# A change to a kernel

A Trainium2 kernel in Tile. Each change is traced through the code before it is run; then its result is given, and at the end why.

## The inputs

From the reference program:

~~~python
D_MODEL = 1024
BATCH = 1
SEQ = 512
DEPTH = 2
DA_HEADS = 4
DA_QK_DIM = 64
DA_V_DIM = 2 * DA_QK_DIM
DA_QK_WIDTH = DA_HEADS * 2 * DA_QK_DIM
DA_WIDTH = DA_HEADS * DA_V_DIM
ROPE_THETA = 500000.0
ROT_DIM = DA_QK_DIM // 4
Q_BLOCK = 128
HG_HEADS = 4
HG_K_DIM = 128
HG_V_DIM = 128
HG_K_WIDTH = HG_HEADS * HG_K_DIM
HG_V_WIDTH = HG_HEADS * HG_V_DIM
HG_CHUNK = 64
FFN_HIDDEN = -(-8 * D_MODEL // (3 * 256)) * 256
NORM_EPS = 1e-6
IN_SIZES = (DA_QK_WIDTH, DA_QK_WIDTH, DA_WIDTH,
            HG_K_WIDTH, HG_K_WIDTH, HG_K_WIDTH, HG_V_WIDTH, HG_V_WIDTH,
            D_MODEL, D_MODEL)
IN_WIDTH = sum(IN_SIZES)
DEPTH_2 = 1
N_Q_HEADS = 8
N_KV_HEADS = 2
HEAD_DIM = 64
Q_GROUP = N_Q_HEADS // N_KV_HEADS
ATTN_WIDTH = N_Q_HEADS * HEAD_DIM
KV_WIDTH = N_KV_HEADS * HEAD_DIM
WINDOW = 128
BLOCK = 128
N_BUCKETS = 32
MAX_DISTANCE = 128
NEG_INF = -1e30
SSM_WIDTH = D_MODEL // 2
SSM_GROUP = 16
SSM_GROUPS = SSM_WIDTH // SSM_GROUP
SSM_STATE = 64
DT_MIN = 1e-3
def setup_inputs(seed=0):
    out = dict(first_inputs(seed))
    for name, value in second_inputs(seed + 1).items():
        if name != "x":
            out[name + "_2"] = value
    return out
def setup_inputs(seed=0):
    import zlib
    import numpy as np
    out = dict(_drawn_inputs(seed))
    spreads = {}
    factors = {'da_norm': 3.727,
     'hg_norm': 6.02,
     'ffn_norm': 2.699,
     'sinks_2': 8.0,
     'lam_re_2': 64.0,
     'b_re_2': 3.062,
     'b_im_2': 3.071,
     'c_re_2': 3.086,
     'c_im_2': 3.091}
    for name, (base, spread) in spreads.items():
        noise = np.random.default_rng([zlib.crc32(name.encode()), seed]).standard_normal(out[name].shape)
        drawn = base * np.exp(spread * noise) if base else spread * noise
        out[name] = __import__('jax').numpy.asarray(drawn.astype(out[name].dtype))
    for name, factor in factors.items():
        out[name] = (out[name] * factor).astype(out[name].dtype)
    return out
~~~

## The kernel

This version passes the check below. Parts that the changes do not touch are left out, as marked.

~~~python
from contextlib import ExitStack
from itertools import chain
import math
import numpy as np
import concourse.bass as bass
import concourse.tile as tile
from concourse import mybir
from concourse._compat import with_exitstack
F32 = mybir.dt.float32
F32R = mybir.dt.float32r
I32 = mybir.dt.int32
U8 = mybir.dt.uint8
AF = mybir.ActivationFunctionType
ALU = mybir.AluOpType
AX = mybir.AxisListType
PSUM = bass.MemoryType.PSUM
D = 1024
S = 512
FH = 2816
EPS = 1e-6
# ... lines 21 to 58 left out
def model_kernel(ctx: ExitStack, tc: tile.TileContext, I, O, dbg=None):
    nc = tc.nc
    V, A, P, PE = nc.vector, nc.scalar, nc.gpsimd, nc.tensor
    def pool(stack, name, bufs=1, **kw):
# ... lines 63 to 69 left out
    xgp = pool(ctx, "xg")
# ... lines 71 to 78 left out
    def mm_ps():
        return mmp.tile([128, 512], F32, name="mm", tag="mm", bufs=3)
    def at_ps():
        return atp.tile([128, 512], F32, name="at", tag="at", bufs=2)
# ... lines 83 to 90 left out
    def mark(label):
        if dbg is not None and "_marks" in dbg:
            dbg["_marks"].append((label, int(nc.cur_bb.bb.instructions[-1].name.split("-")[1])))
    def dump(name, ap):
        if dbg is not None and name in dbg:
# ... lines 96 to 98 left out
    P.dma_start(out=prow0, in_=I["attn_norm"][0].rearrange("(a b) -> a b", b=128))
    A.dma_start(out=ident, in_=I["ident"])
# ... lines 101 to 107 left out
    V.tensor_scalar(out=ones, in0=ident, scalar1=0.0, scalar2=1.0, op0=ALU.mult, op1=ALU.add)
# ... lines 109 to 113 left out
    V.memset(eps2[:, 0:4], EPS * EPS)
    V.memset(eps2[:, 4:8], EPS)
# ... lines 116 to 122 left out
    def load_params(t0):
        nc.sync.dma_start(out=cf, in_=I["cf"])
        r0 = 0
        for name, n in PARAM_ROWS:
            ap = I[name]
# ... lines 128 to 131 left out
        da = I["da_lambda"]
        nc.sync.dma_start(out=lamt, in_=bass.AP(da.tensor, da.offset, [[0, 128], [64, 8], [1, 64]]))
        cmt = []
        for a, n, tag in ((0, 4, "hKT"), (4, 3, "hW1")):
            t = t0.tile([128, n, 128], I32, name=tag, tag=tag, bufs=1)
            nc.sync.dma_start(out=t, in_=I["cm"][:, a * 128:(a + n) * 128].rearrange("p (a b) -> p a b", b=128))
# ... lines 138 to 140 left out
    xg = xgp.tile([128, 8, 2, S], F32R, name="xg")
# ... lines 142 to 148 left out
    def x_store(m, src=None):
        A.dma_start(out=xd[:, m, :], in_=cur["x"][:, m, :] if src is None else src)
    def xs(k):
        return xg[:, k, 0, :], xg[:, k, 1, :]
    def col(name, i):
        return pcol[:, rows[name] + i:rows[name] + i + 1]
    def wsplit(raw, keep=None):
        n = raw.shape[1]
        p, nb = (wp, 6) if keep is None else (keep, 8)
        hi = p.tile([128, 512], F32R, name="whi", tag="whi", bufs=nb)
        lo = p.tile([128, 512], F32R, name="wlo", tag="wlo", bufs=nb)
        A.activation(out=hi[:, :n], in_=raw, func=AF.Copy)
        V.tensor_tensor(out=lo[:, :n], in0=raw, in1=hi[:, :n], op=ALU.subtract)
        return hi[:, :n], lo[:, :n]
    class WChunk:
        def __init__(self, W, k0, kn, c0, cn, loader=None, keep=None):
            self.raw = wp.tile([128, 1024], F32, name="wraw", tag="wraw", bufs=4)
            rv = self.raw[:, :kn * cn].rearrange("p (k c) -> p k c", c=cn)
            if loader is None:
                nc.sync.dma_start(out=rv, in_=W[k0 * 128:(k0 + kn) * 128, c0:c0 + cn].rearrange("(k p) c -> p k c", p=128))
            else:
                loader(rv)
            self.cn, self.n, self.parts, self.keep = cn, kn * cn, {}, keep
        def __call__(self, k, m):
            o = k * self.cn
            q = o // 512
            if q not in self.parts:
                self.parts[q] = wsplit(self.raw[:, q * 512:min(q * 512 + 512, self.n)], self.keep)
            o += m.start - q * 512
            return tuple(t[:, o:o + m.stop - m.start] for t in self.parts[q])
    def mm3(ps, ah, al, bh, bl, first, last):
        PE.matmul(out=ps, lhsT=ah, rhs=bh, start=first, stop=False)
        PE.matmul(out=ps, lhsT=ah, rhs=bl, start=False, stop=False)
        PE.matmul(out=ps, lhsT=al, rhs=bh, start=False, stop=last)
    def stack_split(src, dst):
        keys = dst.shape[1] == 4
        for c in range(2):
            own, other = slice(c * 64, c * 64 + 64), slice(64 - c * 64, 128 - c * 64)
            A.activation(out=dst[own, c, :], in_=src[own, :], func=AF.Copy)
            if keys:
                A.activation(out=dst[other, c, :], in_=src[own, :], func=AF.Copy)
                P.memset(dst[other, 2 + c, :].bitcast(F32), 0.0)
            V.tensor_tensor(out=dst[own, 2 + c, :] if keys else dst[other, c, :], in0=src[own, :], in1=dst[own, c, :],
                            op=ALU.subtract)
    def mm_stacked(pss, q, k):
        for c in range(2):
            PE.matmul(out=pss[c], lhsT=q[:, c, :], rhs=k[:, c, :], start=True, stop=False)
            PE.matmul(out=pss[c], lhsT=q[:, c, :], rhs=k[:, 2 + c, :], start=False, stop=True)
    def projA(W, c0, nm, xsf, K=8, kbase=0, loader=None, hooks=None):
        pss = [mm_ps() for _ in range(nm)]
        kc = 8 // nm
        for k0 in range(0, K, kc):
            kn = min(kc, K - k0)
            w = WChunk(W, kbase + k0, kn, c0, 128 * nm, loader and (lambda rv: loader(rv, k0, kn)))
            for ka in range(0, kn, 4 // nm):
                for m in range(nm):
                    for k in range(ka, min(kn, ka + 4 // nm)):
                        xh, xl = xsf(k0 + k)
                        wh, wl = w(k, slice(m * 128, (m + 1) * 128))
                        mm3(pss[m], wh, wl, xh, xl, k0 + k == 0, k0 + k == K - 1)
            if hooks is not None:
                next(hooks, None)
        return pss
    def projA3(specs, xsf, hooks=None):
        banks = [mm_ps(), mm_ps(), mm_ps(), at_ps(), at_ps(), hg_ps()]
        pss = [banks[0:2], [banks[2], banks[5]], banks[3:5]]
        for k0 in (0, 4):
            for (W, c0), ps in zip(specs, pss):
                w = WChunk(W, k0, 4, c0, 256)
                for ka in (0, 2):
                    for m in range(2):
                        for k in (ka, ka + 1):
                            xh, xl = xsf(k0 + k)
                            wh, wl = w(k, slice(m * 128, (m + 1) * 128))
                            mm3(ps[m], wh, wl, xh, xl, k0 + k == 0, k0 + k == 7)
                if hooks is not None:
                    next(hooks, None)
        return pss
    def rstd_cols(cps):
        n = cps.shape[1]
        c = stile([128, 4], "rc")[:, :n]
        V.tensor_scalar(out=c, in0=cps, scalar1=EPS, scalar2=None, op0=ALU.add)
        r = stile([128, 4], "rr")[:, :n]
        P.tensor_tensor(out=r, in0=c, in1=mhalf[:, :n], op=ALU.pow)
        return r
    def bcast_cols(r, tag="bc"):
# ... lines 235 to 239 left out
        bc = stile([128, 512], tag, bufs=1)[:, :n * 128]
        A.copy(out=bc, in_=bp)
        return bc
# ... lines 243 to 252 left out
    class Norm:
# ... lines 254 to 256 left out
        def on(self, m, x):
            sc = {} if self.pre is None else {"scale": self.pre[:, m:m + 1]}
# ... lines 259 to 265 left out
        def finish(self):
            self.cols = rstd_cols(sum_cols([self.ss], inv1024))
            yield
            self.bc = bcast_cols(self.cols)
            yield
    def split_gain(m, x, g):
        A.activation(out=xg[:, m, 0, :], in_=x, func=AF.Copy, scale=g)
        V.scalar_tensor_tensor(out=xg[:, m, 1, :], in0=x, scalar=g, in1=xg[:, m, 0, :], op0=ALU.mult, op1=ALU.subtract)
    class FirstNorm:
        def start(self, ah, va, vb, Win):
            self.xt = [ah.tile([128, 4, 512], F32, name="H4", tag="H4", bufs=2) for _ in range(2)]
            self.xm = [va[:, m, :] for m in range(4)] + [vb[:, m, :] for m in range(4)]
            self.ah, pre = ah, {}
            for q in range(4):
                nc.sync.dma_start(out=self.xt[q // 2][:, :, q % 2 * 256:q % 2 * 256 + 256],
                                  in_=I["x"][0, :, q * 256:q * 256 + 256].rearrange("(t p) c -> p t c", p=128))
                if q % 2 == 0:
                    pre[q] = WChunk(Win, q, 2, 1024, 512)
# ... lines 284 to 287 left out
            for _ in range(WARM):
# ... lines 289 to 292 left out
            for m in range(4):
                self.tile(m)
                if m % 2:
                    pre[0](m // 2, slice(0, 512))
            return pre
        def tile(self, m):
# ... lines 299 to 302 left out
            A.activation(out=xg[:, m, 0, :], in_=tp, func=AF.Copy, scale=g)
            V.scalar_tensor_tensor(out=xg[:, m, 1, :], in0=tp, scalar=g, in1=xg[:, m, 0, :],
# ... lines 305 to 308 left out
        def finish(self):
# ... lines 310 to 321 left out
            V.tensor_scalar(out=self.ms, in0=self.ms, scalar1=1.0 / 1024, scalar2=EPS, op0=ALU.mult, op1=ALU.add)
# ... lines 323 to 325 left out
            self.bc = bcast_cols(self.cols)
# ... lines 327 to 330 left out
        V.tensor_scalar(out=tmp, in0=ang, scalar1=1.0 / TWO_PI, scalar2=0.25 * shift, op0=ALU.mult, op1=ALU.add)
        V.tensor_scalar(out=tmp, in0=tmp, scalar1=MAGIC, scalar2=None, op0=ALU.add)
        V.tensor_scalar(out=tmp, in0=tmp, scalar1=-MAGIC, scalar2=None, op0=ALU.add)
        V.scalar_tensor_tensor(out=out, in0=tmp, scalar=-CW[0], in1=ang, op0=ALU.mult, op1=ALU.add)
        V.scalar_tensor_tensor(out=out, in0=tmp, scalar=-CW[1], in1=out, op0=ALU.mult, op1=ALU.add)
        V.scalar_tensor_tensor(out=out, in0=tmp, scalar=-CW[2], in1=out, op0=ALU.mult, op1=ALU.add)
        if shift:
            V.tensor_scalar(out=out, in0=out, scalar1=math.pi / 2, scalar2=None, op0=ALU.add)
        V.tensor_scalar(out=out, in0=out, scalar1=PI_LO, scalar2=-PI_LO, op0=ALU.min, op1=ALU.max)
# ... lines 340 to 346 left out
    def rope_tables(t0, ropeC, ropeS):
# ... lines 348 to 350 left out
        nc.sync.dma_start(out=pi, in_=I["positions"].to_broadcast([128, 512]))
        pf = t()
        V.tensor_copy(out=pf, in_=pi)
        V.tensor_scalar(out=pf, in0=pf, scalar1=fcol, scalar2=None, op0=ALU.mult)
# ... lines 355 to 357 left out
        V.tensor_scalar(out=ropeS, in0=ropeS, scalar1=sgn, scalar2=None, op0=ALU.mult)
        A.dma_start(out=roped[:, 0, :], in_=ropeC)
        A.dma_start(out=roped[:, 1, :], in_=ropeS)
    def small_tables(t0, lamt, cmt):
# ... lines 362 to 364 left out
        V.tensor_tensor(out=lpr, in0=lamt[:, 0::2, :], in1=lamt[:, 1::2, :], op=ALU.mult)
        lsum = stile([128, 4], "lsum", bufs=1)
        V.tensor_reduce(out=lsum, in_=lpr, axis=AX.X, op=ALU.add)
        P.tensor_tensor(out=lsum, in0=ecol[:, 0:4], in1=lsum, op=ALU.pow)
        V.tensor_tensor(out=fg, in0=pcol[:, rows["final_norm"]:rows["final_norm"] + 8],
                        in1=pcol[:, rows["norm_mix_pre_2"]:rows["norm_mix_pre_2"] + 8], op=ALU.mult)
        fn = pcol[:, rows["final_norm"]:rows["final_norm"] + 8]
        V.tensor_tensor(out=fgs, in0=fn, in1=fn, op=ALU.mult)
        V.tensor_scalar(out=fgs, in0=fgs, scalar1=EPS, scalar2=None, op0=ALU.add)
        half = stile([128, 8], "half", bufs=1)
        V.memset(half, 0.5)
        P.tensor_tensor(out=fgs, in0=fgs, in1=half, op=ALU.pow)
# ... lines 377 to 389 left out
        V.tensor_tensor(out=mx, in0=lg[:, :, 0, :], in1=lg[:, :, 1, :], op=ALU.max)
# ... lines 391 to 393 left out
        P.tensor_tensor(out=ex.rearrange("p a b c -> p (a b c)"), in0=ecol[:, 0:16],
                        in1=ex.rearrange("p a b c -> p (a b c)"), op=ALU.pow)
        yield
        den = sp.tile([128, 2, 4], F32, name="den")
        V.tensor_tensor(out=den, in0=ex[:, 0], in1=ex[:, 1], op=ALU.add)
        V.reciprocal(out=den, in_=den)
        for l in range(2):
            V.tensor_tensor(out=ex[:, l], in0=ex[:, l], in1=den, op=ALU.mult)
        V.tensor_tensor(out=lbc[:, 0], in0=ex[:, 0], in1=ex[:, 1], op=ALU.add)
        V.tensor_tensor(out=lbc[:, 0], in0=lbc[:, 0], in1=ex[:, 0], op=ALU.subtract)
        V.tensor_scalar(out=lbc[:, 1], in0=lbc[:, 0], scalar1=-1.0, scalar2=1.0, op0=ALU.mult, op1=ALU.add)
        yield
    def bias_table(sp):
        rb = stile([32, 8], "rb", bufs=1)
        P.dma_start(out=rb, in_=I["rel_bias_2"])
# ... lines 409 to 411 left out
        R = sp.tile([8, 384], F32, name="R")
        V.memset(R, NEG)
        V.tensor_copy(out=R[:, 128:256], in_=vp[0:8, 0:128])
        P.dma_start(out=Rd, in_=R)
        P.dma_start(out=Rx, in_=Rd.unsqueeze(1).to_broadcast([8, 128, 384]))
    def hl_split(src, dst):
        A.activation(out=dst[:, 0, :], in_=src, func=AF.Copy)
        V.tensor_tensor(out=dst[:, 1, :], in0=src, in1=dst[:, 0, :], op=ALU.subtract)
    def head_norm(out, gain, extra=None):
        ssq = stile([128, 4], "hss")
        for t in range(4):
            jk = stile([128, 128], "hjk")
            A.activation(out=jk, in_=out[:, t * 128:(t + 1) * 128], func=AF.Square, accum_out=ssq[:, t:t + 1])
        yield
        V.tensor_scalar(out=ssq, in0=ssq, scalar1=1.0 / 128, scalar2=EPS, op0=ALU.mult, op1=ALU.add)
        r = stile([128, 4], "rr")
        P.tensor_tensor(out=r, in0=ssq, in1=mhalf[:, 0:4], op=ALU.pow)
        yield
        ov = out.rearrange("p (a b) -> p a b", b=128)
        V.tensor_tensor(out=ov, in0=ov, in1=r.unsqueeze(2).to_broadcast([128, 4, 128]), op=ALU.mult)
# ... lines 432 to 435 left out
        if extra is None:
            A.activation(out=out, in_=tp, func=AF.Copy, scale=gain)
        else:
            V.scalar_tensor_tensor(out=out, in0=tp, scalar=gain, in1=extra, op0=ALU.mult, op1=ALU.mult)
        yield
    def gate(Wg, c0, p, tag, bufs, hooks=None):
        out = []
        for ps in projA(Wg, c0, 2, xs, hooks=hooks):
# ... lines 444 to 448 left out
    def gated(o, W, gA, loader=None, extra=iter(())):
        for mq in range(4):
            ya = projA(W, mq * 256, 2, lambda k: (o[:, k, 0, :], o[:, k, 1, :]), K=4,
                       loader=loader and (lambda rv, k0, kn: loader(rv, mq)))
            for j in range(2):
                g = gA[mq * 2 + j]
                V.tensor_tensor(out=g, in0=ya[j], in1=g, op=ALU.mult)
            next(extra, None)
    def gated_add(o, W, gA, gB, mrg, extra=iter(())):
        for mq in range(4):
            yb = projA(W, mq * 256, 2, lambda k: (o[:, k, 0, :], o[:, k, 1, :]), K=4)
            gb = gB(mq)
            for j in range(2):
                V.tensor_tensor(out=gb[j], in0=yb[j], in1=gb[j], op=ALU.mult)
                V.tensor_tensor(out=gb[j], in0=gb[j], in1=gA[mq * 2 + j], op=ALU.add)
                hl_split(gb[j], mrg[:, mq * 2 + j])
            next(extra, None)
    def attn_layer(l, nrm, xstack, setup=None):
        Win = I["w_in"][l]
        with ExitStack() as mst:
            with ExitStack() as st:
# ... lines 470 to 472 left out
                with ExitStack() as s2:
                    last = heads(l, Win, nrm, oA, oB, op_, pool(s2, "ah"))
                mp = pool(st, "mg")
                extra = iter(()) if setup is None else setup(mp)
                mark("gateA")
                gA = []
                for mq in range(4):
                    gA += gate(Win, 4096 + mq * 256, mp, "gA", 8, last)
                mark("w_a")
                oAs = mp.tile([128, 4, 2, 512], F32R, name="oAs", tag="oS")
                for h in range(4):
                    hl_split(oA[:, h, :], oAs[:, h])
                gated(oAs, I["w_a"][l], gA, extra=extra)
                mark("gateB")
                gB = []
                for mq in range(2):
                    gB.append(gate(Win, 5120 + mq * 256, mp, "gB", 4))
                    next(extra, None)
                mark("w_b")
                mrg = right_tile(mst, "mrg", [128, 8, 2, 512], F32R)
                oBs = mp.tile([128, 4, 2, 512], F32R, name="oBs", tag="oS")
                for h in range(4):
                    hl_split(oB[:, h, :], oBs[:, h])
                def gb(mq):
                    if mq < 2:
                        gB.append(gate(Win, 5120 + (mq + 2) * 256, mp, "gB", 4))
                    return gB[mq]
                gated_add(oBs, I["w_b"][l], gA, gb, mrg, extra)
                dump(f"oA{l}", oA)
                dump(f"oB{l}", oB)
            mark("w_o")
# ... lines 504 to 506 left out
            for mq in range(4):
                pss = projA(I["w_o"][l], mq * 256, 2, lambda k: (mrg[:, k, 0, :], mrg[:, k, 1, :]))
                for j in range(2):
                    m = mq * 2 + j
                    V.tensor_tensor(out=xT[:, m, :], in0=pss[j], in1=xT[:, m, :], op=ALU.add)
# ... lines 512 to 515 left out
    def heads(l, Win, nrm, oA, oB, op_, ah):
# ... lines 517 to 520 left out
        def projV(c0, dst, hooks=None, pre={}):
            banks = [mm_ps(), mm_ps(), mm_ps(), at_ps()]
            for k0 in range(0, 8, 2):
                w = pre.get(k0) or WChunk(Win, k0, 2, c0, 512)
                for k in range(2):
                    xh, xl = xs(k0 + k)
                    wh, wl = w(k, slice(0, 512))
                    for t in range(4):
                        ts_ = slice(t * 128, (t + 1) * 128)
                        mm3(banks[t], xh[:, ts_], xl[:, ts_], wh, wl, k0 + k == 0, k0 + k == 7)
                if hooks is not None:
                    next(hooks, None)
            rcol = nrm.cols
            for t in range(4):
                A.activation(out=dst[:, t, :], in_=banks[t], func=AF.Copy, scale=rcol[:, t:t + 1])
        def proj_rope(c0, tag):
            mark("proj_" + tag)
            ps = projA(Win, c0, 1, xs)[0]
# ... lines 539 to 544 left out
            dst = ah.tile([128, 2 if tag == "aq" else 4, 512], F32R, name=tag, tag=tag, bufs=2)
            stack_split(t1, dst)
            return dst
# ... lines 548 to 551 left out
        def proj_h(h, rest=None):
            mark(f"projH{h}")
# ... lines 554 to 572 left out
            ks = ah.tile([128, 512], F32, name="hks", tag="hks", bufs=1)
            V.tensor_tensor(out=ks, in0=H4[:, 0, :], in1=H4[:, 3, :], op=ALU.add)
            if rest is not None:
                rest()
                mark(f"projH{h}")
            dps = hg_ps()
            for b in range(4):
                sl = slice(b * 128, (b + 1) * 128)
                PE.matmul(out=dps[:, sl], lhsT=ks[:, sl], rhs=q[:, sl], start=True, stop=True)
# ... lines 582 to 588 left out
        def attn(h, q, k):
            o = mi_ps()
            for i in range(4):
                mark(f"attn{h}")
# ... lines 593 to 595 left out
                qs = slice(i * 128, (i + 1) * 128)
                pss = [at_ps(), at_ps()]
                mm_stacked(pss, q[:, :, qs], k)
                for c in range(2):
                    ps = pss[c]
                    V.tensor_reduce(out=mx[:, c:c + 1], in_=ps, axis=AX.X, op=ALU.max)
# ... lines 602 to 617 left out
                mark(f"attn{h}")
# ... lines 619 to 626 left out
        def hgrn(h, H4, F2, Wd, sg, KT):
# ... lines 628 to 630 left out
            for li, hh in enumerate(LEVELS + [128]):
                nb = 512 // (2 * hh)
                mark(f"hgrn{h}")
                if hh <= 64:
# ... lines 635 to 638 left out
                    for b in range(4):
                        sl = slice(b * 128, (b + 1) * 128)
# ... lines 641 to 644 left out
                else:
                    ps = hg_ps()
                    for b in range(4):
                        sl, tl = slice(b * 128, (b + 1) * 128), slice((b ^ 1) * 128, (b ^ 1) * 128 + 128)
# ... lines 649 to 652 left out
                for half in range(2):
                    v = H4[:, 2 * half:2 * half + 2, :].rearrange("p d (n two h) -> p d n two h", two=2, h=hh)
                    tgt = v[:, :, :, half, :]
                    mul = Tv[:, :, :, 1 - half]
                    if hh == 128 and half == 0:
                        for d in range(2):
                            for n in range(nb):
                                A.activation(out=tgt[:, d, n, :], in_=tgt[:, d, n, :], func=AF.Copy,
                                             scale=mul[:, d, n:n + 1])
                    elif hh == 1:
                        V.tensor_tensor(out=tgt.rearrange("p d n h -> p d (n h)"),
                                        in0=tgt.rearrange("p d n h -> p d (n h)"), in1=mul, op=ALU.mult)
                    else:
                        V.tensor_tensor(out=tgt, in0=tgt, in1=mul.unsqueeze(3).to_broadcast([128, 2, nb, hh]),
# ... lines 667 to 672 left out
            mark(f"hgrn{h}")
            vs = slice(h * 128, (h + 1) * 128)
            ps = hg_ps()
            for b in range(4):
                sl = slice(b * 128, (b + 1) * 128)
# ... lines 678 to 681 left out
            mark(f"hgrn{h}")
# ... lines 683 to 689 left out
            mark(f"hgrn{h}")
            o = hg_ps()
            for t in range(4):
                tl = slice(t * 128, (t + 1) * 128)
# ... lines 694 to 702 left out
        def both(*gens):
            gens = list(gens)
            while gens:
                for g in list(gens):
                    n = 2 if getattr(g, "__name__", "") == "hgrn" else 1
                    for _ in range(n):
# ... lines 709 to 711 left out
        mark("projV")
        hooks = nrm.finish()
        projV(1024, va, hooks, nrm.start(ah, va, vb, Win) if l == 0 else {})
        if l == 0:
            raw = load_params(ah)
            rope_tables(ah, Crs, Srs)
            small_tables(ah, *raw)
        mark("projV")
        projV(3072, vb, hooks)
        rbc = cur["rbc"] = nrm.bc
# ... lines 722 to 736 left out
    def ffn_layer(l, nrm, on_x, extra=None):
        xT = cur["x"]
        with ExitStack() as st:
# ... lines 740 to 742 left out
            acts = {}
            def up(j, pg=None, pu=None):
                mark("up")
                pg = pg or projA(I["w_gate"][l], j * 128, 2, xs)
# ... lines 747 to 752 left out
                pu = pu or projA(I["w_up"][l], j * 128, 2, xs)
                for i in range(2):
                    V.tensor_tensor(out=ss[i], in0=pu[i], in1=ss[i], op=ALU.mult)
                    a = fp.tile([128, 2, 512], F32R, name="a", tag="a", bufs=12)
                    hl_split(ss[i], a)
                    acts[j + i] = a
            def down(g, last):
                mark("down")
                g0, n = groups[g]
                for mq in range(4):
                    pss = projA(I["w_down"][l], mq * 256, 2, lambda k: (acts[g0 + k][:, 0, :], acts[g0 + k][:, 1, :]),
                                K=n, kbase=g0)
                    for i in range(2):
                        m = mq * 2 + i
                        t = fp.tile([128, 512], F32, name="dt", tag="dt", bufs=2)
                        V.tensor_tensor(out=t, in0=pss[i], in1=rbc, op=ALU.mult)
                        V.tensor_tensor(out=xT[:, m, :], in0=xT[:, m, :], in1=t, op=ALU.add)
                        if last:
                            on_x(m, xT[:, m, :])
            first = projA3([(I["w_gate"][l], 0), (I["w_up"][l], 0), (I["w_gate"][l], 256)], xs,
                           nrm.finish())
            rbc = nrm.bc
            for j in range(0, 22, 2):
                if j == 0:
                    up(j, first[0], first[1])
                elif j == 2:
                    up(j, first[2])
# ... lines 780 to 785 left out
                mark("extra")
                next(extra, None)
            for _ in extra:
# ... lines 789 to 797 left out
    def mul(o, a, b, eng=V):
        eng.tensor_tensor(out=o, in0=a, in1=b, op=ALU.mult)
    def sub(o, a, b, eng=V):
        eng.tensor_tensor(out=o, in0=a, in1=b, op=ALU.subtract)
    def add(o, a, b, eng=V):
        eng.tensor_tensor(out=o, in0=a, in1=b, op=ALU.add)
    def cmul(dr, di, ar, ai, br, bi, tmp, eng=V):
        mul(dr, ar, br, eng)
        mul(tmp, ai, bi, eng)
        sub(dr, dr, tmp, eng)
        mul(di, ar, bi, eng)
        mul(tmp, ai, br, eng)
# ... lines 810 to 812 left out
    def s5_setup(sp):
        fr, fi, abr, abi, e4c, e4s = (s5c[:, j, :] for j in range(6))
        raw = sp.tile([16, 3, 128], F32, name="praw")
        for j, nm in enumerate(("lam_re_2", "lam_im_2")):
            ap = I[nm]
            A.dma_start(out=raw[:, j, :], in_=bass.AP(ap.tensor, ap.offset, [[128, 16], [1, 128]]))
        ld = sp.tile([16, 2], F32, name="pld")
        ap = I["log_dt_2"]
        A.dma_start(out=ld, in_=bass.AP(ap.tensor, ap.offset, [[2, 16], [1, 2]]))
        P.tensor_tensor(out=ld, in0=ecol[0:16, 0:2], in1=ld, op=ALU.pow)
        yield
        V.tensor_copy(out=raw[:, 2, :].rearrange("p (a b) -> p a b", b=64),
# ... lines 825 to 827 left out
        for j in range(3):
            PE.transpose(tp[:, j * 16:(j + 1) * 16], raw[:, j, :], ident[0:16, 0:16])
        pp = sp.tile([128, 12, 16], F32, name="pp")
        V.tensor_copy(out=pp[:, 0:3, :], in_=tp[:, 0:48].rearrange("p (a b) -> p a b", b=16))
        lr, li, dt, th, mag, ct, sn, nr, den, t0, t1, t2 = (pp[:, j, :] for j in range(12))
        mul(th, li, dt)
        mul(t0, lr, dt)
# ... lines 835 to 838 left out
        mul(abr, mag, ct)
        mul(abi, mag, sn)
        V.tensor_scalar(out=nr, in0=abr, scalar1=-1.0, scalar2=None, op0=ALU.add)
        mul(den, lr, lr)
        mul(t0, li, li)
        add(den, den, t0)
        V.reciprocal(out=den, in_=den)
        mul(fr, nr, lr)
        mul(t0, abi, li)
        add(fr, fr, t0)
        mul(fr, fr, den)
        mul(fi, abi, lr)
        mul(t0, nr, li)
        sub(fi, fi, t0)
        mul(fi, fi, den)
        mul(mg4, mag, mag)
        mul(mg4, mg4, mg4)
        cc, ss_ = ct, sn
        for o1, o2 in ((t1, t2), (e4c, e4s)):
            mul(o1, cc, cc)
            mul(t0, ss_, ss_)
            sub(o1, o1, t0)
            mul(o2, cc, ss_)
# ... lines 862 to 865 left out
    def s5_params(sp, tiles):
        dsk = sp.tile([32, 16], F32, name="dsk")
        ap = I["d_skip_2"]
# ... lines 869 to 876 left out
        for i in tiles:
            bb = sp.tile([128, 2, 4, 16], F32, name="bb", tag="bb", bufs=1)
            for j, nm in enumerate(("b_re_2", "b_im_2")):
                ap = I[nm]
# ... lines 881 to 895 left out
            R = sp.tile([128, 2, 4, NC_], F32, name="Rt", tag="Rt", bufs=1)
# ... lines 897 to 903 left out
            while n < NC_:
# ... lines 905 to 907 left out
                if n < NC_:
                    mul(ec[:, 2, :], ec[:, 0, :], ec[:, 0, :], P)
                    mul(ec[:, 3, :], ec[:, 1, :], ec[:, 1, :], P)
                    mul(ec[:, 4, :], ec[:, 0, :], ec[:, 1, :], P)
# ... lines 912 to 915 left out
            for j, nm in enumerate(("c_re_2", "c_im_2")):
                ap = I[nm]
# ... lines 918 to 959 left out
    for l in range(2):
        with ExitStack() as xstack:
# ... lines 962 to 973 left out
            with ExitStack() as st:
                st.enter_context(tc.manual_schedule(engines={mybir.EngineType.Pool}))
                sp = pool(st, "s5p")
                extra = s5_params(sp, (2 * l, 2 * l + 1))
                ffn_layer(l, nrm, on_x, chain(lower_bounds(sp), extra) if l == 0 else extra)
            if l == 0:
                nrm1 = n1
            else:
# ... lines 982 to 999 left out
                Win = I["w_in_2"][0]
                first = projA3([(Win, 512), (Win, 768), (Win, 1024)], xs, both_norms())
# ... lines 1002 to 1004 left out
    def local_attention(lp, oL, kvp):
# ... lines 1006 to 1011 left out
        si = I["sinks_2"]
# ... lines 1013 to 1018 left out
        mark("kv")
        pad(lp, 992)
        kt = lp.tile([128, 512], F32, name="kt", tag="kt", bufs=1)
        V.tensor_tensor(out=kt, in0=kvp[0], in1=rbc, op=ALU.mult)
# ... lines 1023 to 1025 left out
        V.tensor_tensor(out=vt, in0=kvp[1], in1=rbc, op=ALU.mult)
# ... lines 1027 to 1032 left out
        mark("q2")
# ... lines 1034 to 1040 left out
        mark("local")
        for n in range(4):
# ... lines 1043 to 1045 left out
            for i0 in (0, 2):
                pvs = [at_ps().rearrange("p (a b) -> p a b", b=256) for _ in range(2)]
                qsl = slice(n * 128, (n + 1) * 128)
                ksl = slice((n - 1) * 128 + j0, (n + 1) * 128)
                for i in range(2):
                    mm_stacked([pvs[kv][:, i, j0:] for kv in range(2)], qs[i0 + i][:, :, qsl], kh[:, :, ksl])
                for kv in range(2):
# ... lines 1053 to 1057 left out
                    V.tensor_reduce(out=mx, in_=lg[:, :, j0:], axis=AX.X, op=ALU.max)
# ... lines 1059 to 1084 left out
    def s5(sp, U4, z):
        for i in range(4):
# ... lines 1087 to 1092 left out
            R = sp.tile([128, 2, 4, NC_], F32, name="R", tag="R", bufs=2)
            A.dma_start(out=R, in_=Rtd[:, :, 4 * i:4 * i + 4, :])
            ma = sp.tile([128, 4, NC_], F32, name="ma", tag="ma", bufs=1)
            A.copy(out=ma, in_=mg4[:, 4 * i:4 * i + 4].unsqueeze(2).to_broadcast([128, 4, NC_]))
            P.memset(ma[:, :, 0:1], 0.0)
            px = [at_ps(), at_ps()]
            for s in range(4):
                for ri in range(2):
                    PE.matmul(out=px[ri][:, s * NC_:(s + 1) * NC_], lhsT=BT[:, s, ri, :], rhs=U4[:, 4 * i + s, :],
                              start=True, stop=True)
            Rc, Rs = (R[:, j].rearrange("p s n -> p (s n)") for j in range(2))
            def big(tag, bufs=1):
                return sp.tile([128, 512], F32, name=tag, tag=tag, bufs=bufs)
            xr, xi, tq, tq2 = big("xr"), big("xi"), big("tq"), big("tq2")
            mul(xr, px[0], Rc)
            mul(tq, px[1], Rs)
            add(xr, xr, tq)
            mul(xi, px[1], Rc)
            mul(tq2, px[0], Rs)
            sub(xi, xi, tq2)
            mav = ma.rearrange("p s n -> p (s n)")
            for t in (xr, xi):
                V.tensor_tensor_scan(out=t, data0=mav, data1=t, initial=0.0, op0=ALU.mult, op1=ALU.add)
# ... lines 1116 to 1125 stand in the diff
            for s in range(4):
                PE.matmul(out=py[:, s * NC_:(s + 1) * NC_], lhsT=T[:, s, :], rhs=U4[:, 4 * i + s, :], start=True, stop=False)
                for ri, hs in enumerate((hr, hi)):
                    PE.matmul(out=py[:, s * NC_ + 1:(s + 1) * NC_], lhsT=CA[:, s, ri, :],
                              rhs=hs[:, s * NC_:(s + 1) * NC_ - 1], start=False, stop=ri == 1)
            z4 = big("z4", 2)
            A.activation(out=z4, in_=py, func=AF.Gelu_apprx_tanh)
            for j in range(C):
                A.dma_start(out=zd[128 * i:128 * i + 128, j, :].rearrange("(s r) n -> r s n", r=32),
                            in_=z4[32 * j:32 * j + 32, :].rearrange("p (s n) -> p s n", s=4))
            A.dma_start(out=z[:, i, :], in_=zd[128 * i:128 * i + 128].rearrange("p j n -> p (j n)"))
        yield
    post = ExitStack()
    with ExitStack() as mst:
        with ExitStack() as st:
            op_ = pool(st, "o2")
            oL = op_.tile([128, 4, 512], F32, name="oL")
            z = op_.tile([128, 4, 512], F32, name="z")
            gp_ = pool(st, "gates2")
            def aload(rv, mq):
                W = I["w_attn_branch_2"][0]
                for kv in range(2):
                    nc.sync.dma_start(out=rv[kv * 64:kv * 64 + 64, :, :],
                                      in_=W[kv * 256:kv * 256 + 256, mq * 256:(mq + 1) * 256]
                                      .rearrange("(i d) c -> d i c", d=64))
            with ExitStack() as s0:
                up_ = pool(s0, "u2")
                U4 = up_.tile([128, 16, NC_], F32, name="U4")
                with ExitStack() as s2:
                    lp = pool(s2, "la")
                    mark("u")
                    for i in range(2):
                        for j, ps in enumerate(first[1 + i]):
                            u = lp.tile([128, C, NC_], F32, name="u", tag="u", bufs=2)
                            V.tensor_tensor(out=u.rearrange("p j n -> p n j"), in0=ps.rearrange("p (n j) -> p n j", j=C),
                                            in1=rbc.rearrange("p (n j) -> p n j", j=C), op=ALU.mult)
                            A.dma_start(out=ud[256 * i + 128 * j:256 * i + 128 * j + 128], in_=u)
                    for j in range(C):
                        A.dma_start(out=U4[32 * j:32 * j + 32, :, :], in_=ud[:, j, :].rearrange("(s r) n -> r s n", r=32))
                    local_attention(lp, oL, first[0])
                ol_ = pool(s0, "ols")
                oLs = ol_.tile([128, 4, 2, 512], F32R, name="oLs")
                for i in range(4):
                    hl_split(oL[:, i, :], oLs[:, i])
                with ExitStack() as s2:
                    scan = s5(pool(s2, "s5"), U4, z)
                    def steps(n):
                        mark("s5")
                        for _ in range(n):
                            next(scan, None)
                    gA, gB = [], []
                    for mq in range(4):
                        mark("gateA2")
# ... lines 1179 to 1191 stand in the diff
            zs = mp.tile([128, 4, 2, 512], F32R, name="zs", tag="zz")
            for i in range(4):
                hl_split(z[:, i, :], zs[:, i])
            sg = mp.tile([128, 8, 512], F32, name="sg")
            zg = mp.tile([128, 4, 2, 512], F32R, name="zg", tag="zz")
            for i in range(2):
                for j, ps in enumerate(projA(I["w_glu_2"][0], i * 256, 2, lambda k: (zs[:, k, 0, :], zs[:, k, 1, :]), K=4)):
                    A.activation(out=sg[:, 2 * i + j, :], in_=ps, func=AF.Sigmoid)
            gB.append(gate(Win, 2304 + 768, gp_, "gB", 8))
            for i in range(4):
                gt = sg[:, 4 + i, :]
                V.tensor_tensor(out=gt.rearrange("p (n j) -> p n j", j=C),
                                in0=sg[:, i, :].rearrange("p (j n) -> p n j", j=C),
                                in1=z[:, i, :].rearrange("p (j n) -> p n j", j=C), op=ALU.mult)
                hl_split(gt, zg[:, i])
            mark("w_ssm")
            mrg = right_tile(mst, "mrg2", [128, 8, 2, 512], F32R, "mrg")
            gated_add(zg, I["w_ssm_branch_2"][0], gA, lambda mq: gB[mq], mrg)
        mark("w_out")
        x_load(post)
        xT = cur["x"]
        with ExitStack() as st:
# ... lines 1214 to 1217 left out
            for mq in range(2):
                pss = projA(I["w_out_2"][0], mq * 256, 2, lambda k: (mrg[:, k, 0, :], mrg[:, k, 1, :]))
                for j in range(2):
                    m = mq * 2 + j
                    pn.on(m, pss[j])
                    A.activation(out=yo[:, m, :], in_=pss[j], func=AF.Copy, scale=gpost[m])
            def hsl(hs):
                return slice(hs * 256, hs * 256 + 256)
            def last_pair(w, hs, p, k0, ps):
                for m in range(2):
                    for k in range(k0, k0 + 4):
                        wh, wl = w[p, k0](k - k0, slice(m * 128, (m + 1) * 128))
                        mm3(ps[p][:, m * 256:(m + 1) * 256], wh, wl, mrg[:, k, 0, hsl(hs)], mrg[:, k, 1, hsl(hs)],
                            m == 0 and k == 0, m == 1 and k == 7)
            def evac(hs, p, ps):
                sq = cur["xp"].tile([128, 512], F32, name="sq", tag="sq", bufs=2)
                A.activation(out=sq, in_=ps[p], func=AF.Square)
                for j in range(2):
                    A.activation(out=yo[:, 4 + 2 * p + j, hsl(hs)], in_=ps[p][:, hsl(j)], func=AF.Copy,
                                 scale=gpost[4 + 2 * p + j])
                ss = pn.ss[:, hsl(hs)]
                if p == 1:
                    return [ss, sq[:, hsl(0)], sq[:, hsl(1)]]
                for j in range(2):
                    V.tensor_tensor(out=ss, in0=ss, in1=sq[:, hsl(j)], op=ALU.add)
# ... lines 1243 to 1249 stand in the diff
                    V.scalar_tensor_tensor(out=xg[:, m, 1, hsl(hs)], in0=xm, scalar=g, in1=xg[:, m, 0, hsl(hs)],
                                           op0=ALU.mult, op1=ALU.subtract)
            w = {(p, k0): WChunk(I["w_out_2"][0], k0, 4, 512 + p * 256, 256, keep=keep) for p in range(2) for k0 in (0, 4)}
            ps = [[mm_ps(), mm_ps()], [mm_ps(), at_ps()]]
            for p in range(2):
                for k0 in (0, 4):
                    last_pair(w, 0, p, k0, ps[0])
                parts = evac(0, p, ps[0])
            last_pair(w, 1, 0, 0, ps[1])
            r = rstd_cols(sum_cols(parts, inv1024))
            last_pair(w, 1, 0, 4, ps[1])
            bc = bcast_cols(r)
            evac(1, 0, ps[1])
            residual(0, bc, 0, 3)
            last_pair(w, 1, 1, 0, ps[1])
            residual(0, bc, 3, 6)
            last_pair(w, 1, 1, 4, ps[1])
            parts = evac(1, 1, ps[1])
            residual(0, bc, 6, 8)
            Wf = I["w_ff_in_2"][0]
            banks = [mm_ps(), at_ps(), mm_ps(), mm_ps(), at_ps(), hg_ps()]
            first = [banks[0:2], banks[2:4], banks[4:6]]
            w = {(p, k0): WChunk(Wf, k0, 4, p * 256, 256, keep=keep) for p in range(2) for k0 in (0, 4)}
            def first_pair(hs, p, k0):
                for ka in (0, 2):
                    for m in range(2):
                        for k in (k0 + ka, k0 + ka + 1):
                            wh, wl = w[p, k0](k - k0, slice(m * 128, (m + 1) * 128))
                            mm3(first[p][m][:, hsl(hs)], wh, wl, xg[:, k, 0, hsl(hs)], xg[:, k, 1, hsl(hs)], k == 0, k == 7)
# ... lines 1279 to 1281 left out
            bc = bcast_cols(r, "hbc")
            residual(1, bc, 0, 4)
            first_pair(0, 1, 0)
            residual(1, bc, 4, 8)
# ... lines 1286 to 1290 left out
    with ExitStack() as st:
# ... lines 1292 to 1299 left out
        for k0 in (0, 4):
            w = WChunk(Wf, k0, 4, 512, 256)
            for ka in (0, 2):
                for m in range(2):
                    for k in (ka, ka + 1):
                        xh, xl = xs(k0 + k)
                        wh, wl = w(k, slice(m * 128, (m + 1) * 128))
                        mm3(first[2][m], wh, wl, xh, xl, k0 + k == 0, k0 + k == 7)
                token_major((k0 + ka, k0 + ka + 1))
        post.close()
        fp = pool(st, "ff2")
        gpb = fp.tile([128, D], F32, name="gpb")
        gp = I["norm_mlp_post_2"]
        A.dma_start(out=gpb, in_=bass.AP(gp.tensor, gp.offset, [[0, 128], [1, D]]))
        acc = fp.tile([128, 4, D], F32, name="acc")
        ssq = fp.tile([128, 4, 4], F32, name="ssq")
        r2 = fp.tile([128, 4], F32, name="r2")
        acts = {}
        def up(g):
            for j in range(g * 8, g * 8 + 8, 2):
                for i, ps in enumerate(first[j // 2] if j < 6 else projA(I["w_ff_in_2"][0], j * 128, 2, xs)):
                    t = hp.tile([128, 512], F32, name="t", tag="t", bufs=3)
                    A.activation(out=t, in_=ps, func=AF.Relu)
                    V.tensor_tensor(out=t, in0=t, in1=t, op=ALU.mult)
                    a = hp.tile([128, 2, 512], F32R, name="a", tag="a", bufs=16)
                    hl_split(t, a)
# ... lines 1326 to 1337 stand in the diff
        def evac(g, t, csl, o):
            dst = acc[:, t, csl]
            if g == 0:
                A.activation(out=dst, in_=o, func=AF.Copy, scale=r2[:, t:t + 1])
            else:
                V.scalar_tensor_tensor(out=dst, in0=o, scalar=r2[:, t:t + 1], in1=dst, op0=ALU.mult, op1=ALU.add)
        def down_half(g, ch):
            pss = [at_ps(), at_ps(), tp_ps(), mi_ps()] if ch == 0 else [mm_ps(), mm_ps(), mm_ps(), hg_ps()]
            csl = slice(ch * 512, ch * 512 + 512)
            for k0 in range(0, 8, 2):
                w = WChunk(W2, g * 8 + k0, 2, ch * 512, 512)
                for k in range(2):
                    for t in range(4):
                        a = acts[g * 8 + k0 + k]
                        tsl = slice(t * 128, (t + 1) * 128)
                        wh, wl = w(k, slice(0, 512))
                        mm3(pss[t], a[:, 0, tsl], a[:, 1, tsl], wh, wl, k0 + k == 0, k0 + k == 7)
            for t in range(4):
                evac(g, t, csl, pss[t])
                if g == 3:
                    for cq in (2 * ch, 2 * ch + 1):
                        squares(t, cq)
                    P.tensor_tensor(out=acc[:, t, csl], in0=acc[:, t, csl], in1=gpb[:, csl], op=ALU.mult)
        def down(g):
# ... lines 1362 to 1391 stand in the diff
                                       op0=ALU.mult, op1=ALU.add)
                rs = stile([128, 1], "frs")
                P.tensor_tensor(out=rs, in0=s1, in1=mhalf[:, 0:1], op=ALU.pow)
                return rs
            def store(t, rs):
                for hf in range(2):
                    cs = slice(hf * 512, hf * 512 + 512)
                    if t < 3 and hf == 1:
                        A.activation(out=acc[:, t, cs], in_=acc[:, t, cs], func=AF.Copy, scale=rs)
                        P.tensor_tensor(out=acc[:, t, cs], in0=acc[:, t, cs], in1=xk[:, t, cs], op=ALU.add)
                    else:
# ... lines 1403 to 1420 stand in the diff
            A.activation(out=acc[:, t, :], in_=xk[:, t, :], func=AF.Square, accum_out=ssq[:, t, 0:1])
        V.tensor_scalar(out=r2, in0=ssq[:, :, 0], scalar1=1.0 / 1024, scalar2=EPS, op0=ALU.mult, op1=ALU.add)
        V.reciprocal(out=r2, in_=r2)
        up(1)
        down(0)
        up(2)
        down(1)
        up(3)
        down(2)
        down(3)
        finish()
def kernel(**inputs):
    import concourse.bacc as _bacc
    from concourse.bass_utils import run_bass_kernel_spmd as _run
    nc = _bacc.Bacc("TRN2", target_bir_lowering=False, num_devices=1)
    arrays, I = {}, {}
    for name, a in list(inputs.items()) + list(shape_constants().items()):
        a = np.ascontiguousarray(a)
        arrays[f"in_{name}_dram"] = a
        I[name] = nc.dram_tensor(f"in_{name}_dram", a.shape, mybir.dt.from_np(a.dtype), kind="ExternalInput").ap()
    O = {"out": nc.dram_tensor("out_0_dram", (1, S, D), F32, kind="ExternalOutput").ap()}
    with tile.TileContext(nc) as tc:
        model_kernel(tc, I, O)
    r = _run(nc, [arrays], core_ids=[0])
    return r.results[0]["out_0_dram"]
~~~

## The check

Each version is built for the chip and then run in the instruction-level simulator with its race detector on. The run must end, and the outputs must be finite and agree with the reference within bounds. A version can fail by a data race, a semaphore race, a deadlock, NaN or inf, wrong values, a read of memory that it has not written, or a refusal by the build. The simulator fills memory that was never written with NaN and refuses most reads of bytes that still belong to an earlier tile. Tile gives a tile its slot at its first write; tiles of one tag take their slots in the order in which the code first writes them, while other ready work may be reordered; a deadlock over slots is found when the kernel is built.

## Change 1, to the kernel above

~~~diff
--- before.py
+++ after.py
@@ -1116,10 +1116,10 @@
             hr, hi = big("hr"), big("hi")
             tq3, tq4 = big("tq"), big("tq2")
             mul(hr, xr, Rc)
-            mul(tq3, xi, Rs, P)
+            mul(tq3, xi, Rs)
             sub(hr, hr, tq3)
             mul(hi, xi, Rc)
-            mul(tq4, xr, Rs, P)
+            mul(tq4, xr, Rs)
             add(hi, hi, tq4)
             yield
             py = hg_ps()
@@ -1179,13 +1179,12 @@
                         gA += gate(Win, 1280 + mq * 256, gp_, "gA", 8)
                         if mq == 3:
                             steps(1)
-                    mark("w_attn")
-                    gated(oLs, I["w_attn_branch_2"][0], gA, aload, extra=map(steps, (0, 1, 0, 1)))
                     for mq in range(3):
                         mark("gateB2")
                         gB.append(gate(Win, 2304 + mq * 256, gp_, "gB", 8))
-                        if mq < 2:
-                            steps(1)
+                        steps(1)
+                    mark("w_attn")
+                    gated(oLs, I["w_attn_branch_2"][0], gA, aload, extra=map(steps, (0, 1, 0, 0)))
             dump("oL", oL)
             mp = pool(st, "mg2")
             mark("glu")
@@ -1243,7 +1242,7 @@
             def residual(hs, bc, m0, m1):
                 for m in range(m0, m1):
                     ym, xm = yo[:, m, hsl(hs)], xT[:, m, hsl(hs)]
-                    (P if m % 2 else V).tensor_tensor(out=ym, in0=ym, in1=bc, op=ALU.mult)
+                    V.tensor_tensor(out=ym, in0=ym, in1=bc, op=ALU.mult)
                     V.tensor_tensor(out=xm, in0=xm, in1=ym, op=ALU.add)
                     g = col("norm_mlp_pre_2", m)
                     A.activation(out=xg[:, m, 0, hsl(hs)], in_=xm, func=AF.Copy, scale=g)
@@ -1326,12 +1325,6 @@
                     acts[j + i] = a
         W2 = I["w_ff_out_2"][0]
         sp3 = fp.tile([128, 4], F32, name="sp3")
-        def group(o, w, g, k0, t, ks, first, last):
-            tsl = slice(t * 128, (t + 1) * 128)
-            for k in ks:
-                a = acts[g * 8 + k0 + k]
-                wh, wl = w(k, slice(0, 256))
-                mm3(o, a[:, 0, tsl], a[:, 1, tsl], wh, wl, first and k0 + k == 0, last and k0 + k == 7)
         def squares(t, cq):
             jk = fp.tile([128, 256], F32, name="jk", tag="jk", bufs=2)
             A.activation(out=jk, in_=acc[:, t, cq * 256:cq * 256 + 256], func=AF.Square, accum_out=ssq[:, t, cq:cq + 1])
@@ -1362,30 +1355,11 @@
             down_half(g, 0)
             if g < 3:
                 down_half(g, 1)
-                return
-            for cq in (2,):
-                pss = [mm_ps() for _ in range(2)]
-                csl = slice(cq * 256, cq * 256 + 256)
-                for k0 in (0, 4):
-                    w = WChunk(W2, g * 8 + k0, 4, cq * 256, 256)
-                    for ka in (0, 2):
-                        for t in range(4):
-                            group(pss[t // 2][:, (t % 2) * 256:(t % 2) * 256 + 256], w, g, k0, t, (ka, ka + 1),
-                                  t % 2 == 0, t % 2 == 1)
-                for t in range(4):
-                    o = pss[t // 2][:, (t % 2) * 256:(t % 2) * 256 + 256]
-                    dst = acc[:, t, csl]
-                    evac(g, t, csl, o)
-                    if g == 3:
-                        squares(t, cq)
-                        P.tensor_tensor(out=dst, in0=dst, in1=gpb[:, csl], op=ALU.mult)
-                        if cq == 2:
-                            V.tensor_reduce(out=sp3[:, t:t + 1], in_=ssq[:, t, 0:3], axis=AX.X, op=ALU.add)
-                            V.tensor_scalar(out=sp3[:, t:t + 1], in0=sp3[:, t:t + 1], scalar1=1.0 / 1024, scalar2=EPS,
-                                            op0=ALU.mult, op1=ALU.add)
         def finish():
-            w = {k0: WChunk(W2, 24 + k0, 4, 768, 256) for k0 in (0, 4)}
-            csl = slice(768, 1024)
+            for k0 in (0, 2, 4, 6):
+                raw = WChunk(W2, 24 + k0, 2, 512, 512).raw
+                for k in range(2):
+                    hl_split(raw[:, k * 512:(k + 1) * 512], xg[:, k0 + k])
             def scaled(t):
                 s1 = stile([128, 1], "fs")
                 V.scalar_tensor_tensor(out=s1, in0=ssq[:, t, 3:4], scalar=1.0 / 1024, in1=sp3[:, t:t + 1],
@@ -1403,18 +1377,40 @@
                         V.scalar_tensor_tensor(out=acc[:, t, cs], in0=acc[:, t, cs], scalar=rs, in1=xk[:, t, cs],
                                                op0=ALU.mult, op1=ALU.add)
                     (A if t == 3 and hf == 1 else nc.sync).dma_start(out=O["out"][0, t * 128:(t + 1) * 128, cs], in_=acc[:, t, cs])
+            def columns(t, c0, cn):
+                o = mm_ps()[:, 0:cn]
+                tsl = slice(t * 128, (t + 1) * 128)
+                cs = slice(c0 - 512, c0 - 512 + cn)
+                for k in range(8):
+                    a = acts[24 + k]
+                    mm3(o, a[:, 0, tsl], a[:, 1, tsl], xg[:, k, 0, cs], xg[:, k, 1, cs], k == 0, k == 7)
+                dst = acc[:, t, c0:c0 + cn]
+                V.scalar_tensor_tensor(out=dst, in0=o, scalar=r2[:, t:t + 1], in1=dst, op0=ALU.mult, op1=ALU.add)
+                for cq in range(c0 // 256, (c0 + cn) // 256):
+                    squares(t, cq)
+                return dst
+            def gain(dst, c0, cn):
+                V.tensor_tensor(out=dst, in0=dst, in1=gpb[:, c0:c0 + cn], op=ALU.mult)
+            def partial(t, n):
+                V.tensor_reduce(out=sp3[:, t:t + 1], in_=ssq[:, t, 0:n], axis=AX.X, op=ALU.add)
+                V.tensor_scalar(out=sp3[:, t:t + 1], in0=sp3[:, t:t + 1], scalar1=1.0 / 1024, scalar2=EPS,
+                                op0=ALU.mult, op1=ALU.add)
             rs = None
             for t in range(4):
-                o = mm_ps()[:, 0:256]
-                for k0 in (0, 4):
-                    group(o, w[k0], 3, k0, t, range(4), True, True)
-                dst = acc[:, t, csl]
-                V.scalar_tensor_tensor(out=dst, in0=o, scalar=r2[:, t:t + 1], in1=dst, op0=ALU.mult, op1=ALU.add)
-                squares(t, 3)
-                if t > 0:
+                if t < 3:
+                    dst, c0, cn = columns(t, 512, 512), 512, 512
+                else:
+                    dst = columns(t, 512, 256)
+                    if rs is not None:
+                        store(t - 1, rs)
+                        rs = None
+                    gain(dst, 512, 256)
+                    dst, c0, cn = columns(t, 768, 256), 768, 256
+                partial(t, 3)
+                if rs is not None:
                     store(t - 1, rs)
                 rs = scaled(t)
-                V.tensor_tensor(out=dst, in0=dst, in1=gpb[:, csl], op=ALU.mult)
+                gain(dst, c0, cn)
             store(3, rs)
         up(0)
         for t in range(4):
~~~

### Trace

1. The hunks in order.
 - s5: two products (`tq3`, `tq4`) move from the Pool engine to the Vector engine; tags `tq`, `tq2`, `hr`, `hi`.
 - Gates: the `gateB2` loop moves ahead of `gated(oLs, ...)`. Each of its three trips now calls `steps(1)`, and the `extra` map becomes (0, 1, 0, 0).
 - `residual`: odd `m` moves from Pool to Vector; buffers `yo`, `bc`.
 - `group` is removed.
 - `down(3)` loses its `cq == 2` block, and with it those `sp3` writes.
 - `finish` loads W2 columns 512..1023 and splits them into `xg`. `columns`, `gain` and `partial` are new; PSUM tag `mm`, buffers `acc`, `ssq`, `sp3`.

2. s5 products. `mul(tq3, xi, Rs)` has two fp32 SBUF inputs and an SBUF output, which is legal on the Vector engine. All tiles involved span 128 partitions, so both inputs start in the same quadrant, and the cross-quadrant hang that the Trainium skill describes in "VectorE: DVE Perf Modes" has no place here. Could the one-slot tags lock? The second `tq` tile needs the first released, whose last reader is `add(xr, xr, tq)`. That is earlier Vector work and depends on nothing later. The first-write order per tag (tq, then tq3) is unchanged. `add(hi, hi, tq4)` frees tq4 for the next `i`. No cycle.

3. Step count of the scan. The printed body of `s5` yields once in each of four trips and once after the loop, so five `next` calls finish `z`; lines 1087 to 1092 are left out. Before: 1 (mq == 3 of gate A), 2 in the map, 2 in gate B, total 5. After: 1, then 3 in gate B, then the map (0, 1, 0, 0) gives 1, total 5. `gated` calls `next(extra, None)` four times, so all map entries are consumed and the fifth step falls after mq = 1. Even if hidden yields existed, the total would be equal to the old one. All five run before `with ... s2` closes the pool, since `gated` stands at the same indentation as the loops. `z` is therefore complete before `hl_split(z[:, i, :], zs[:, i])`.

4. Tags in the moved loop. gA has 8 tiles in 8 slots; gB has 2 per trip, 6 here and 2 more at `2304 + 768`, 8 in 8 slots. No slot has to be freed early. `gated` multiplies gA in place before `gated_add` reads it. `projA` with nm = 2 takes two of the three `mm` banks; a scan step takes two `at` banks and one `hg`, whose readers lie inside the scan itself. Gate B reads `xs` and not the output of `gated`, so moving it breaks no dependence. `steps` is defined ahead of both loops.

5. `residual`. `V.tensor_tensor(out=ym, in0=ym, in1=bc, ...)` precedes `V.tensor_tensor(out=xm, in0=xm, in1=ym, ...)` on the same engine. A read after write on one engine still needs a semaphore, and Tile tracks it from the access of `yo`. Even `m` already took this form. Settled.

6. `finish` weights. `WChunk(W2, 24 + k0, 2, 512, 512).raw` is [128, 1024], filled as k = 2 by c = 512, rows (24 + k0)·128 onward. k0 = 0 covers chunks 24, 25; k0 = 6 covers 30, 31. Each `raw[:, k*512:(k+1)*512]` is [128, 512], and `xg[:, k0 + k]` is [128, 2, 512], as `hl_split` expects. Four chunks fit the four `wraw` slots, each freed by its split.
 Is `xg` still wanted? Its last readers are the matmuls of `up(3)` through `xs`; `down(2)`, `down(3)` and `finish` follow in program order and use `acts`. The splits are write-after-read on one live tile of the `ctx` pool, which Tile orders. `xk` cannot share these bytes, since `up(3)` needs `xg` intact after `xk` was filled.

7. `columns`. t = 0: `o` is one full bank of 512 fp32; eight k give 24 matmuls, start at k = 0 of the first only, stop at k = 7 of the last. `acts[24 + k]` are the last 8 of 16 `a` slots, and nothing is allocated after them. `cs` is 0..511 for c0 = 512; for t = 3 it is 0..255, then 256..511, in separate `mm` tiles. The five tiles rotate over three banks, each freed by its `scalar_tensor_tensor`, which has a single PSUM tensor input as "PSUM — Partial Sum Buffer" in the Trainium skill requires.
 Who wrote `dst` first? `down_half(0, 1)` wrote columns 512..1023 by `evac` with g = 0, then g = 1 and 2 added. The group 3 contribution is now added exactly once, here; `down(3)` stops after `down_half(3, 0)`.

8. Squares and gain. `down_half(3, 0)` writes `ssq` columns 0 and 1 and multiplies columns 0..511 by `gpb`. For t < 3 `columns` writes 2 and 3; for t = 3 it writes 2, then 3. `partial(t, 3)` sums 0..2, scales by 1/1024 and adds EPS, replacing the removed `sp3` writer; `scaled` adds column 3. Does a gain precede a square? `gain` follows `columns` in each branch, and for t = 3 `gain(dst, 512, 256)` touches columns disjoint from 768..1023. Every column gets the gain once: 512 wide for t < 3, twice 256 for t = 3.

9. Stores. t = 0: rs is None, so no store. t = 1, 2: `store(t - 1, rs)` comes before the new `scaled(t)`. t = 3: `store(2, rs)` comes after the first `columns`, rs is set to None, the second `if` skips, and `store(3, rs)` ends. Each tile is stored once, after its gain in program order; the accesses to `acc` by Scalar, Pool, Vector and DMA are all tracked. No printed use of `group` remains.

10. Weighing. No SBUF tile is added, scan steps balance, and sums, gains and stores each occur once. The riskiest new access is the overwrite of `xg`; it is closed by the call order `up(3)`, `down(2)`, `down(3)`, `finish()` with Tile's write-after-read tracking. The forecast is a pass, with residual doubt over the lines left out.

Verdict before the run: it passes the check (chance of passing: 89 in 100).

### Result

The version passed the check.

## Why change 1 passed

A near version deadlocked:

~~~text
DeadlockException: Deadlock detected!
Tile whi_19422 (needed by I-19424, InstActivation from kernel.py::160) is waiting for a slot of tag 'whi' (without tag= or offset=, a tile's tag is its name) of pool 'wts' (bufs=6); all of that tag's slots are held by whi_19380, whi_19387, whi_19394, whi_19401, whi_19408, whi_19415.
Tile mm_19532 (needed by I-19533, InstMatmult from kernel.py::180) is waiting for a slot of tag 'mm' (without tag= or offset=, a tile's tag is its name) of pool 'mmps' (bufs=3); all of that tag's slots are held by mm_19379, mm_19448, mm_19490.
If the tiles on a line above must be live at the same time, raise bufs= for their tag or give some of them another tag.
[cut]
~~~

From that version to this one:

~~~diff
--- before.py
+++ after.py
@@ -1326,11 +1326,4 @@
         W2 = I["w_ff_out_2"][0]
         sp3 = fp.tile([128, 4], F32, name="sp3")
-        def group(o, w, g, k0, t, ks, cs):
-            first = last = True
-            tsl = slice(t * 128, (t + 1) * 128)
-            for k in ks:
-                a = acts[g * 8 + k0 + k]
-                wh, wl = w(k, cs)
-                mm3(o, a[:, 0, tsl], a[:, 1, tsl], wh, wl, first and k0 + k == 0, last and k0 + k == 7)
         def squares(t, cq):
             jk = fp.tile([128, 256], F32, name="jk", tag="jk", bufs=2)
@@ -1364,5 +1357,8 @@
                 down_half(g, 1)
         def finish():
-            w = {k0: WChunk(W2, 24 + k0, 2, 512, 512) for k0 in (0, 2, 4, 6)}
+            for k0 in (0, 2, 4, 6):
+                raw = WChunk(W2, 24 + k0, 2, 512, 512).raw
+                for k in range(2):
+                    hl_split(raw[:, k * 512:(k + 1) * 512], xg[:, k0 + k])
             def scaled(t):
                 s1 = stile([128, 1], "fs")
@@ -1384,6 +1380,9 @@
             def columns(t, c0, cn):
                 o = mm_ps()[:, 0:cn]
-                for k0 in (0, 2, 4, 6):
-                    group(o, w[k0], 3, k0, t, range(2), slice(c0 - 512, c0 - 512 + cn))
+                tsl = slice(t * 128, (t + 1) * 128)
+                cs = slice(c0 - 512, c0 - 512 + cn)
+                for k in range(8):
+                    a = acts[24 + k]
+                    mm3(o, a[:, 0, tsl], a[:, 1, tsl], xg[:, k, 0, cs], xg[:, k, 1, cs], k == 0, k == 7)
                 dst = acc[:, t, c0:c0 + cn]
                 V.scalar_tensor_tensor(out=dst, in0=o, scalar=r2[:, t:t + 1], in1=dst, op0=ALU.mult, op1=ALU.add)
~~~

The easiest break is where the eight split weight pairs of `finish` live while all four `t` read them. The near version asked `w(k, cs)` for them. Each `WChunk(W2, 24 + k0, 2, 512, 512)` has n = 1024, so two parts; four chunks make eight `whi`/`wlo` pairs, and `p, nb = (wp, 6)` gives six slots. At t = 0 the first six pairs are still to be read at t = 1, so none is released, and the seventh waits. The message says this: `whi_19422` waits, six tiles hold the tag. The wait of `mm_19532` is likely a consequence. The rule (six slots, a slot held until its last reader) comes from the code and the message.

This version splits each raw chunk by `hl_split(raw[:, k * 512:(k + 1) * 512], xg[:, k0 + k])` into the live tile `xg`, which has eight places. No `whi` slot is taken, and each `wraw` is released by its split. Overwriting `xg` is sound because `up(3)`, its last printed reader through `xs`, precedes `finish()`, and Tile orders the write after those reads. The earlier kernel used two chunks of 4 × 256, so four pairs within six slots.

On a chip. No chip run of this version is shown, and a pass in the simulator leaves that open.

The trace in hindsight. The forecast was right. Steps 6 and 7 decided it: the weights go to `xg`, read after `up(3)`, and five `mm` tiles rotate over three banks. One detail of step 7 is false: `down_half(0, 1)` is not the first writer of `dst`, because `A.activation(out=acc[:, t, :], in_=xk[:, t, :], func=AF.Square, ...)` writes all of `acc` before `down(0)`. The `evac` with g = 0 then overwrites those values, so the sums are as step 7 says. The trace never counted the `whi` slots, the risk the near version met; its step 6 covers the new storage only by placing the splits in `xg`. The result settles, in the simulator, the doubts about the `xg` overwrite, the moved gate B loop and the five scan steps. Step 3 rested partly on left-out lines of `s5`, step 4 on those of `gate`, and the remark on `xk` in step 6 was inferred from call order.

To carry over. When a loop reuses weights that a lazy splitter allocates, count the split tiles live across all trips against the tag's slots; if they go into an existing tile instead, check that its last reader comes earlier.
